# A change to a kernel

A Trainium2 kernel in Tile. Each change is traced through the code before it is run; then its result is given, and at the end why.

## The inputs

From the reference program:

~~~python
D_MODEL = 1024
BATCH = 1
SEQ = 256
DEPTH = 1
MIX_WIDTH = D_MODEL
HEAD_DIM = 64
A_WIDTH = D_MODEL // 4
B_WIDTH = D_MODEL // 2
C_WIDTH = D_MODEL // 4
A_HEADS = A_WIDTH // HEAD_DIM
B_HEADS = B_WIDTH // HEAD_DIM
C_GROUPS = C_WIDTH // HEAD_DIM
IN_COLS = 2 * A_WIDTH + 3 * B_WIDTH + 2 * C_WIDTH
CHUNK = 128
MOBA_BLOCK = 256
MOBA_TOPK = 3
Q_BLK = 64
CONV_WIDTH = 31
MEM_LEN = 256
X_HEADS = 4
X_HEAD_DIM = D_MODEL // X_HEADS
D_FF = 4 * D_MODEL
EPS = 1e-6
DEPTH_2 = 2
N_MIXERS = 3
GRID_W = 64
Q_BLOCK = 128
D_FF_2 = 2816
FFN_RES = 0.5
DIFF_HEAD_DIM = 64
DIFF_HEADS = D_MODEL // (2 * DIFF_HEAD_DIM)
ROPE_THETA = 500000.0
ROPE_DIMS = DIFF_HEAD_DIM // 4
NA_HEAD_DIM = 64
NA_HEADS = D_MODEL // NA_HEAD_DIM
NA_WIN_H = 8
NA_WIN_W = 16
GQA_HEAD_DIM = 64
GQA_Q_HEADS = D_MODEL // GQA_HEAD_DIM
GQA_KV_HEADS = GQA_Q_HEADS // 4
AXIAL_THETA = 10000.0
N_A = len(range(0, DEPTH_2, N_MIXERS))
N_B = len(range(1, DEPTH_2, N_MIXERS))
_drawn_inputs = setup_inputs
def setup_inputs(seed=0):
    out = dict(first_inputs(seed))
    for name, value in second_inputs(seed + 1).items():
        if name != "x":
            out[name + "_2"] = value
    return out
def setup_inputs(seed=0):
    import zlib
    import numpy as np
    out = dict(_drawn_inputs(seed))
    spreads = {}
    factors = {'gate_ln_g': 10.465,
     'gate_ln_b': 21.841,
     'b_s': 16.519,
     'conv_gn_b': 12.221,
     'na_rpb_2': 5.675,
     'b_dw': 3.172,
     'conv_gn_g': 2.922,
     'diff_lambda_2': 2.835}
    for name, (base, spread) in spreads.items():
        noise = np.random.default_rng([zlib.crc32(name.encode()), seed]).standard_normal(out[name].shape)
        drawn = base * np.exp(spread * noise) if base else spread * noise
        out[name] = __import__('jax').numpy.asarray(drawn.astype(out[name].dtype))
    for name, factor in factors.items():
        out[name] = (out[name] * factor).astype(out[name].dtype)
    return out
~~~

## The kernel

This version passes the check below. Parts that the changes do not touch are left out, as marked.

~~~python
import math
from contextlib import ExitStack, contextmanager
import numpy as np
import concourse.bass as bass
import concourse.tile as tile
from concourse import mybir
F32 = mybir.dt.float32
F32R = mybir.dt.float32r
AF = mybir.ActivationFunctionType
ALU = mybir.AluOpType
AX = mybir.AxisListType
SEQ = 256
D = 1024
KT = 8
EPS = 1e-6
BIG = 1e30
LAM_INIT = 0.8 - 0.6 * math.exp(-0.3 * 0)
LATE = 300
SIDE_TAPS = 6
PHASES = ["mix", "cross", "rffn", "s00", "diff", "s01", "s10", "na", "s11"]
GAINS = {
    "mix": (("pre_mix_g", 0), ("post_mix_g", 0), 1.0),
    "cross": (("pre_x_g", 0), ("post_x_g", 0), 1.0),
    "rffn": (("pre_ffn_g", 0), ("post_ffn_g", 0), 1.0),
    "s00": (("norm_g_2", 0, 0), ("norm_g_2", 0, 1), 0.5),
    "diff": (("norm_g_2", 0, 2), ("norm_g_2", 0, 3), 1.0),
    "s01": (("norm_g_2", 0, 4), ("norm_g_2", 0, 5), 0.5),
    "s10": (("norm_g_2", 1, 0), ("norm_g_2", 1, 1), 0.5),
    "na": (("norm_g_2", 1, 2), ("norm_g_2", 1, 3), 1.0),
    "s11": (("norm_g_2", 1, 4), ("norm_g_2", 1, 5), 0.5),
}
GAIN_ROWS = [("mem_g", 0)] + [GAINS[p][j] for p in PHASES for j in (0, 1)]
SWIGLU = {
    "s00": ("ffn1_wg_2", "ffn1_wu_2", "ffn1_wd_2", 0),
    "s01": ("ffn2_wg_2", "ffn2_wu_2", "ffn2_wd_2", 0),
    "s10": ("ffn1_wg_2", "ffn1_wu_2", "ffn1_wd_2", 1),
    "s11": ("ffn2_wg_2", "ffn2_wu_2", "ffn2_wd_2", 1),
}
def rows(name, k, c0=0, n=1024, idx=0):
    return ((name, idx, k, c0, n),)
def cols(name, c0, idx=0):
    return tuple((name, idx, k, c0, 128) for k in range(KT))
class Slots:
    def __init__(self, pool, name, n):
        self.pool, self.name = pool, name
        self.free = [f"{name}{i}" for i in range(n)]
        self.held = {}
        self.low = n
        self.count = 0
    def get(self, shape, dtype=F32):
        tag = self.free.pop(0)
        self.low = min(self.low, len(self.free))
        self.count += 1
        t = self.pool.tile(shape, dtype, name=f"{tag}_{self.count}", tag=tag, bufs=1)
        self.held[id(t)] = (t, tag)
        return t
    def put(self, *ts):
        for t in ts:
            self.free.append(self.held.pop(id(t))[1])
class Kernel:
    def __init__(self, ctx, tc, aps, specs, out, phases):
        self.tc, self.nc, self.aps, self.out = tc, tc.nc, aps, out
        self.specs, self.phases = specs, phases
        nc = self.nc
        con = ctx.enter_context(tc.tile_pool(name="con", bufs=1))
        big = ctx.enter_context(tc.tile_pool(name="big", bufs=1))
        psum = ctx.enter_context(tc.tile_pool(name="psum", bufs=1, space=bass.MemoryType.PSUM))
        self.con = con
        self.stat = ctx.enter_context(tc.tile_pool(name="stat", bufs=12))
        self.RAW = Slots(big, "raw", 4)
        self.WHL = Slots(big, "whl", 11)
        self.L = Slots(big, "big", 6)
        self.S = Slots(big, "sml", 19)
        self.B = Slots(psum, "bank", 8)
        self.x = con.tile([128, 2, D], F32, name="x")
        self.ident = con.tile([128, 128], F32, name="ident")
        self.mhalf = con.tile([128, 16], F32, name="mhalf")
        nc.vector.memset(self.mhalf, -0.5)
        self.klo = [con.tile([128, 2, SEQ], F32R, name=f"klo{i}") for i in range(3)]
        for t in self.klo:
            nc.gpsimd.memset(t[64:128, 0].bitcast(F32), 0.0)
            nc.gpsimd.memset(t[0:64, 1].bitcast(F32), 0.0)
        self.n_klo = 0
        self.n_dma = self.n_split = self.n_use = 0
        self.ready = {}
        self.flip = 0
        self.bg = []
        self.pend = None
        self.half_done = []
    def w_dma(self, most=1 << 30):
        while self.n_dma < min(len(self.specs), most) and self.RAW.free:
            t = self.RAW.get([128, 1024])
            self.nc.sync.dma_start(out=t, in_=self.aps["w"][self.n_dma])
            self.ready[self.n_dma] = t
            self.n_dma += 1
    def w_hi(self, n=1):
        for _ in range(n):
            i = self.n_split
            if i >= self.n_dma or not self.WHL.free:
                return
            raw = self.ready[i]
            t = self.WHL.get([128, 2, 1024], F32R)
            with self.later_by(LATE):
                self.nc.scalar.activation(out=t[:, 0], in_=raw, func=AF.Copy)
            self.half_done.append((i, raw, t))
            self.n_split += 1
    def w_lo(self):
        for i, raw, t in self.half_done:
            with self.later_by(LATE):
                self.nc.vector.tensor_sub(out=t[:, 1], in0=raw, in1=t[:, 0].bitcast(F32))
            self.RAW.put(raw)
            self.ready[i] = t
        self.half_done = []
        self.w_dma()
    @contextmanager
    def later_by(self, n):
        was = self.tc.cur_priority
        self.tc.cur_priority = was + n
        yield
        self.tc.cur_priority = was + 1
    def pump(self, n=1):
        for _ in range(n):
            self.w_hi()
            self.w_lo()
        self.background(3)
    def background(self, n):
        for _ in range(min(n, len(self.bg))):
            self.bg.pop(0)()
    def W(self, spec):
        assert self.specs[self.n_use] == spec, (self.n_use, self.specs[self.n_use], spec)
        self.w_lo()
        self.w_dma()
        while self.n_split <= self.n_use:
            was = self.n_split
            self.w_hi()
            self.w_lo()
            assert self.n_split > was, "no room for a weight piece"
        t = self.ready.pop(self.n_use)
        self.n_use += 1
        return t
    def done(self, p):
        self.WHL.put(p)
        self.pump(2 if len(self.WHL.free) > 2 else 1)
    def st(self, n=1):
        return self.stat.tile([128, 16], F32, name="st", tag="st")[:, :n]
    def mm3(self, out, ah, al, bh, bl, first, last):
        mm = self.nc.tensor.matmul
        mm(out, lhsT=ah, rhs=bh, start=first, stop=False)
        mm(out, lhsT=ah, rhs=bl, start=False, stop=False)
        mm(out, lhsT=al, rhs=bh, start=False, stop=last)
    def hilo(self, hi, lo, src):
        self.nc.scalar.activation(out=hi, in_=src, func=AF.Copy)
        self.nc.vector.tensor_sub(out=lo, in0=src, in1=hi.bitcast(F32))
    def table(self, func):
        self.nc.scalar.activation(out=self.st(), in_=self.mhalf[:, 0:1], func=func)
    def evac(self, out, src):
        self.flip ^= 1
        if self.flip:
            self.nc.scalar.activation(out=out, in_=src, func=AF.Copy)
        else:
            self.nc.vector.tensor_copy(out=out, in_=src)
    def rsqrt(self, out, ms, scale=None):
        n = ms.shape[-1]
        t = self.st(n)
        if scale is None:
            self.nc.gpsimd.tensor_scalar(out=t, in0=ms, scalar1=EPS, scalar2=None, op0=ALU.add)
        else:
            self.nc.gpsimd.tensor_scalar(
                out=t, in0=ms, scalar1=scale, scalar2=EPS, op0=ALU.mult, op1=ALU.add
            )
        self.nc.gpsimd.tensor_tensor(out=out, in0=t, in1=self.mhalf[:, :n], op=ALU.pow)
    def rsqrt2(self, out, a, b):
        t = self.st()
        self.nc.gpsimd.tensor_scalar(
            out=t, in0=a, scalar1=b, scalar2=EPS, op0=ALU.add, op1=ALU.add
        )
        self.nc.gpsimd.tensor_tensor(out=out, in0=t, in1=self.mhalf[:, :1], op=ALU.pow)
    def load_gain(self, row):
        g = []
        for j in range(2):
            t = self.S.get([128, 512])
            self.nc.sync.dma_start(out=t, in_=self.aps["gains"][GAIN_ROWS.index(row), :, 512 * j : 512 * j + 512])
            g.append(t)
        return g
    def gains_for(self, ph):
        i = self.phases.index(ph)
        self.post_g = self.load_gain(GAINS[ph][1])
        self.pre_g = self.load_gain(GAINS[self.phases[i + 1]][0]) if i + 1 < len(self.phases) else None
    def pre_vec(self, half, ss, gain, src=None):
        nc = self.nc
        src = self.x if src is None else src
        r = self.st()
        self.rsqrt2(r, ss[:, 0:1], ss[:, 1:2])
        h = []
        for j in range(2):
# ... lines 196 to 199 left out
            )
            h.append(t)
        return h
    def squares(self, half, src=None):
        src = self.x if src is None else src
        ss = self.st(2)
        junk = self.S.get([128, 512])
        for j in range(2):
            self.nc.scalar.activation(
                out=junk, in_=src[:, half, 512 * j : 512 * j + 512], func=AF.Square,
                scale=1.0 / 32, accum_out=ss[:, j : j + 1],
            )
        self.S.put(junk)
        return ss
    def chain(self, half, acc, factor, dst):
        nc = self.nc
        ss, s2 = self.st(2), self.st(2)
        r = self.st()
        yg = []
        for j in range(2):
            t = self.S.get([128, 512])
            yg.append(t)
            junk = self.S.get([128, 512])
            nc.scalar.activation(
                out=junk, in_=acc[j], func=AF.Square, scale=1.0 / 32, accum_out=ss[:, j : j + 1]
            )
            nc.vector.scalar_tensor_tensor(
# ... lines 227 to 234 left out
        for j in range(2):
            xs = self.x[:, half, 512 * j : 512 * j + 512]
            nc.vector.scalar_tensor_tensor(
                out=xs, in0=yg[j], scalar=r, in1=xs, op0=ALU.mult, op1=ALU.add
            )
            if self.pre_g is None:
                nc.sync.dma_start(
                    out=self.out[128 * half : 128 * half + 128, 512 * j : 512 * j + 512], in_=xs
                )
            else:
                nc.scalar.activation(
                    out=yg[j], in_=xs, func=AF.Square, scale=1.0 / 32, accum_out=s2[:, j : j + 1]
                )
        self.S.put(*yg)
        if half:
            self.S.put(*self.post_g)
        self.w_lo()
        if self.pre_g is None:
            return
        yield
# ... lines 255 to 257 left out
        yield
        if not dst:
            dst.extend(self.new_feat())
        for j in range(2):
# ... lines 262 to 264 left out
    def to_feat(self, half, h, dst):
        for j in range(2):
            self.feat4(half, h[j], dst[j])
        self.S.put(*h)
    def feat4(self, half, src, dst, n=4, k0=0):
        b = self.B.get([128, 512])
        for c in range(n):
            self.nc.tensor.transpose(b[:, 128 * c : 128 * c + 128], src[:, 128 * c : 128 * c + 128], self.ident)
        s = b[:, : 128 * n].rearrange("p (k t) -> p k t", k=n)
        sl = slice(128 * half, 128 * half + 128)
        self.hilo(dst[:, k0 : k0 + n, 0, sl], dst[:, k0 : k0 + n, 1, sl], s)
        self.B.put(b)
    def feat_both(self, src, dst, n, k0):
        b = self.B.get([128, 512])
        for c in range(n):
            for half in range(2):
                o = 256 * c + 128 * half
                self.nc.tensor.transpose(b[:, o : o + 128], src(half)[:, 128 * c : 128 * c + 128], self.ident)
        s = b[:, : 256 * n].rearrange("p (k t) -> p k t", k=n)
        self.hilo(dst[:, k0 : k0 + n, 0], dst[:, k0 : k0 + n, 1], s)
        self.B.put(b)
    def new_feat(self):
        return [self.L.get([128, 4, 2, SEQ], F32R) for _ in range(2)]
    def kt(self, ft, k, half=None):
        t = ft[k // 4]
        sl = slice(0, SEQ) if half is None else slice(128 * half, 128 * half + 128)
        return t[:, k % 4, 0, sl], t[:, k % 4, 1, sl]
    def tok_piece(self, acc, lhs, p, first, last):
        for j in range(2):
            self.tok_half(acc, lhs, p, j, first, last)
    def tok_half(self, acc, lhs, p, j, first, last):
        c = slice(512 * j, 512 * j + 512)
        self.mm3(acc[j], lhs[0], lhs[1], p[:, 0, c], p[:, 1, c], first, last)
    def feat_cols(self, out, p, ft):
        for k in range(KT):
            c = slice(128 * k, 128 * k + 128)
            xh, xl = self.kt(ft, k)
            self.mm3(out, p[:, 0, c], p[:, 1, c], xh, xl, k == 0, k == KT - 1)
    def feat_wide(self, out, p, ft):
        mm = self.nc.tensor.matmul
        for k in range(KT):
            c = slice(128 * k, 128 * k + 128)
            x = ft[k // 4][:, k % 4].rearrange("p a t -> p (a t)")
            if k < KT - 1:
                mm(out, lhsT=p[:, 0, c], rhs=x, start=k == 0, stop=False)
            mm(out[:, :SEQ], lhsT=p[:, 1, c], rhs=x[:, :SEQ], start=False, stop=False)
            if k == KT - 1:
                mm(out, lhsT=p[:, 0, c], rhs=x, start=False, stop=True)
    def add_parts(self, out, b):
        self.nc.scalar.activation(out=out, in_=b[:, SEQ:], func=AF.Copy)
        self.nc.vector.tensor_tensor(out=out, in0=out, in1=b[:, :SEQ], op=ALU.add)
        self.B.put(b)
    def piece_pass(self, acc, x, p, part, first, last):
        for j in range(2):
            c = slice(512 * j, 512 * j + 512)
            self.nc.tensor.matmul(acc[j], lhsT=x, rhs=p[:, part, c], start=first, stop=last)
    def xstage(self, ft, specs, each, mid=None, early=None):
        ps = []
        for half in range(2):
# ... lines 324 to 343 left out
    def step(self):
        if self.pend is not None:
            next(self.pend, None)
# ... lines 347 to 359 left out
        for n, (first, lhs, get, after) in enumerate(lag1):
# ... lines 361 to 374 left out
    def later(self, spec):
        cell = []
        def get():
            if not cell:
                cell.append(self.W(spec))
            return cell[0]
        return get
    def ffn(self, ph, ft):
# ... lines 383 to 395 left out
        plan, LAG = self.ffn_plan(nf, nch, relu)
        hid = {}
        tok = {}
        def hid_of(f):
            if f // 4 not in hid:
                hid[f // 4] = self.L.get([128, 4, 2, SEQ], F32R)
            return hid[f // 4]
        def each(half, b):
            ts = []
            if relu:
# ... lines 406 to 418 left out
        def chunk(half):
            for j, t in enumerate(tok[half]):
                self.feat4(half, t, hid_of(4 * j))
                self.S.put(t)
# ... lines 423 to 469 left out
    def hk(self, hid, f, half):
        t = hid[f // 4]
        sl = slice(128 * half, 128 * half + 128)
        return t[:, f % 4, 0, sl], t[:, f % 4, 1, sl]
    @staticmethod
    def ffn_plan(nf, nch, relu):
        LAG = 7
        step = 2 if relu else 1
        ups = [list(range(f, f + step)) for f in range(nch, nf, step)]
        plan, d = [], 0
# ... lines 480 to 490 left out
        rest = list(range(d, total))
        if rest:
            plan.append(([], rest))
        return plan, LAG
    def values(self, ft, specs, mid=None):
        v = self.L.get([128, 2, D])
        def each(half, acc):
            for j in range(2):
                self.evac(v[:, half, 512 * j : 512 * j + 512], acc[j])
            self.B.put(*acc)
        self.xstage(ft, specs, each, mid)
        return v
    def value_parts(self, ft, specs, mid=None):
        v = [self.L.get([128, 2, D], F32R) for _ in range(2)]
        def each(half, acc):
            for j in range(2):
                c = slice(512 * j, 512 * j + 512)
                self.hilo(v[0][:, half, c], v[1][:, half, c], acc[j])
            self.B.put(*acc)
        self.xstage(ft, specs, each, mid)
        return v
    def scale_rows(self, e, sm, r):
        self.nc.vector.reciprocal(out=r, in_=sm)
        for half in range(2):
            self.nc.vector.tensor_scalar(
                out=e[:, half], in0=e[:, half], scalar1=r[:, half : half + 1], scalar2=None, op0=ALU.mult
            )
    def turn_parts(self, e):
        b = self.B.get([128, 512])
        for kt in range(2):
            for half in range(2):
                c = 256 * kt + 128 * half
                self.nc.tensor.transpose(b[:, c : c + 128], e[:, half, 128 * kt : 128 * kt + 128], self.ident)
        self.S.put(e)
        t = [self.S.get([128, 512], F32R) for _ in range(2)]
        self.hilo(t[0], t[1], b)
        self.B.put(b)
        return t
    def weigh(self, out, v, t, c):
        for kt in range(2):
            q = slice(256 * kt, 256 * kt + 256)
            self.mm3(out, v[0][:, kt, c], v[1][:, kt, c], t[0][:, q], t[1][:, q], kt == 0, kt == 1)
    def qk_parts(self, qsrc, ksrc, scale):
# ... lines 534 to 550 left out
        return q, k, kl
    def qk_product(self, out, parts, x, c):
        q, k, kl = parts
        n = out.shape[-1]
        self.nc.tensor.matmul(out, lhsT=q[:, x, c], rhs=k[:, x, 0:n], start=True, stop=False)
        self.nc.tensor.matmul(out, lhsT=q[:, x, c], rhs=kl[:, x, 0:n], start=False, stop=True)
    def hilo_scaled(self, hi, lo, src, scale):
        self.nc.scalar.activation(out=hi, in_=src, func=AF.Copy, scale=scale)
        self.nc.vector.scalar_tensor_tensor(
            out=lo, in0=src, scalar=scale, in1=hi.bitcast(F32), op0=ALU.mult, op1=ALU.subtract
        )
    def turn(self, e):
        b = self.B.get([128, 512])
        for kt in range(2):
            for half in range(2):
                c = 256 * kt + 128 * half
                self.nc.tensor.transpose(b[:, c : c + 128], e[:, half, 128 * kt : 128 * kt + 128], self.ident)
        self.S.put(e)
        t = self.S.get([128, 512])
        self.evac(t, b)
        self.B.put(b)
        return t
    def out_items(self, name, ot, idx=0):
        items = []
        for k in range(KT):
            get = self.later(rows(name, k, idx=idx))
            after = (lambda k=k: self.L.put(ot[k // 4])) if k % 4 == 3 else None
            items.append((k == 0, lambda half, k=k: self.kt(ot, k, half), get, after))
        return items
    def out_part(self, acc, items):
        for first, lhs, get, _ in items:
            self.tok_piece(acc, lhs(0), get(), first, False)
            self.pump()
    def out_rest(self, acc, items):
        for first, lhs, get, after in items:
            self.tok_piece(acc, lhs(1), get(), first, False)
            self.WHL.put(get())
            if after is not None:
                after()
            self.pump()
    def new_acc(self):
        return [self.B.get([128, 512]) for _ in range(2)]
    def na(self, ft):
        nc = self.nc
        NH = 16
# ... lines 596 to 598 left out
        def load_bias(h):
            if h < NH:
                t = self.S.get([128, 2, SEQ])
                nc.sync.dma_start(out=t, in_=self.aps["na_bias"][h])
                bias[h] = t
        pb = {}
        def proj(j, part):
            if j >= NH // 2:
                return
            if part == 0:
                pb[j] = self.B.get([128, 512])
            p = self.W(cols(w, 1024 * part + 128 * j))
            self.feat_cols(pb[j][:, 256 * part : 256 * part + 256], p, ft)
            if part == 1:
                b = pb.pop(j)
                qk[j] = self.qk_parts(b[:, 0:SEQ], b[:, SEQ:], 0.125)
                self.B.put(b)
            self.done(p)
# ... lines 617 to 655 left out
        items = self.out_items("na_w_out_2", ot)
        acc = None
        def mid():
            load_bias(0)
            proj(0, 0)
            proj(0, 1)
            load_bias(1)
            self.table(AF.Exp)
# ... lines 664 to 684 left out
    def diff(self, ft):
        nc = self.nc
        NH = 8
        w = "diff_w_in_2"
        CT = self.S.get([128, 2, SEQ])
        ST = self.S.get([128, 2, SEQ])
# ... lines 691 to 695 left out
        def proj(h, part):
# ... lines 697 to 716 left out
            self.done(p)
        def parts(h):
            t = qk[h]
            qk[h] = self.qk_parts(t[:, 0:SEQ], t[:, SEQ:], 1.0)
            self.S.put(t)
# ... lines 722 to 780 left out
        def normalise(h):
            b, r, f, t = av.pop(h)
            nc.vector.tensor_tensor(out=f, in0=f, in1=r, op=ALU.mult)
            for half in range(2):
                nc.vector.scalar_tensor_tensor(
                    out=t[:, half], in0=b[:, half, 0:128], scalar=f[:, half : half + 1], in1=sg,
                    op0=ALU.mult, op1=ALU.mult,
                )
            self.B.put(b)
            o[h] = t
        def turn_o(h):
            if ot[h // 4] is None:
                ot[h // 4] = self.L.get([128, 4, 2, SEQ], F32R)
            t = o.pop(h)
            self.feat_both(lambda half: t[:, half], ot[h // 4], 1, h % 4)
            self.S.put(t)
        items = self.out_items("diff_w_out_2", ot)
        acc = None
        def consts():
            for t, n in ((CT, "rope_c"), (ST, "rope_s"), (lv, "lam"), (sg, "subln")):
                nc.sync.dma_start(out=t, in_=self.aps[n])
            nc.vector.tensor_tensor(out=lv[:, 0::2], in0=lv[:, 0::2], in1=lv[:, 1::2], op=ALU.mult)
            nc.vector.tensor_reduce(out=neglam[:, 0:2], in_=lv[:, 0::2], axis=AX.X, op=ALU.add)
            nc.scalar.activation(out=neglam[:, 0:2], in_=neglam[:, 0:2], func=AF.Exp)
            nc.vector.tensor_sub(out=neglam[:, 2:3], in0=neglam[:, 1:2], in1=neglam[:, 0:1])
            nc.vector.tensor_scalar(out=neglam[:, 3:4], in0=neglam[:, 2:3], scalar1=-LAM_INIT, scalar2=None, op0=ALU.add)
            nc.vector.tensor_scalar(out=sg, in0=sg, scalar1=1.0 - LAM_INIT, scalar2=None, op0=ALU.mult)
            self.S.put(lv)
        neglam = self.con.tile([128, 4], F32, name="neglam")
        def mid():
            consts()
            proj(0, 0)
            proj(0, 1)
# ... lines 814 to 853 left out
    def mem_load(self):
        self.mem = self.L.get([128, 2, D])
        self.nc.sync.dma_start(out=self.mem, in_=self.aps["mem"].rearrange("(h p) d -> p h d", p=128))
        self.mem_g = self.load_gain(("mem_g", 0))
# ... lines 858 to 897 left out
    def cross(self, ft):
        nc = self.nc
        NH = 4
# ... lines 901 to 951 left out
        def value_half(h):
            vp[h] = [self.S.get([128, 2, 256], F32R) for _ in range(2)]
            self.hilo(vp[h][0], vp[h][1], v[:, :, 256 * h : 256 * h + 256])
        def apply(h):
            b = self.B.get([128, 2, SEQ])
            t, w = pt.pop(h), vp.pop(h)
            for dt in range(2):
                self.weigh(b[:, dt], w, t, slice(128 * dt, 128 * dt + 128))
            self.S.put(*t, *w)
            if ot[h // 2] is None:
                ot[h // 2] = self.L.get([128, 4, 2, SEQ], F32R)
            k = slice(2 * (h % 2), 2 * (h % 2) + 2)
            self.hilo(ot[h // 2][:, k, 0], ot[h // 2][:, k, 1], b)
            self.B.put(b)
        items = self.out_items("w_xo", ot)
# ... lines 967 to 997 left out
    def mix(self, ft):
        nc = self.nc
        NH = 8
        S = self.S
# ... lines 1002 to 1005 left out
        bst = self.con.tile([128, 4], F32, name="bst")
        dw = self.con.tile([128, 2, 32], F32, name="dw")
        vt, zg, vn = {}, {}, {}
        y = self.L.get([128, 2, D])
        def consts(*pairs):
            for t, n in pairs:
                nc.sync.dma_start(out=t, in_=self.aps[n])
        def each(half, acc):
            z = S.get([128, 512])
            nc.scalar.activation(out=z, in_=acc[0], func=AF.Gelu)
# ... lines 1016 to 1050 left out
        side = S.get([128, 2, SEQ])
        pads = []
        def mid():
            glu(0)
            self.mem_load()
        def early():
            consts((lng, "gate_ln"), (dw, "dw"), (bst, "b_st"), (wst, "w_st"), (tri, "tri"))
        def tap(ct, j):
            src = pads[ct][:, j : j + SEQ]
            if j > SIDE_TAPS:
                nc.vector.scalar_tensor_tensor(
                    out=cv[:, ct], in0=src, scalar=dw[:, ct, j : j + 1], in1=cv[:, ct],
                    op0=ALU.mult, op1=ALU.add,
                )
            else:
                nc.vector.tensor_scalar(
                    out=cv[:, ct], in0=src, scalar1=dw[:, ct, j : j + 1], scalar2=dw[:, ct, 31:32],
                    op0=ALU.mult, op1=ALU.add,
                )
# ... lines 1070 to 1092 left out
        def side_tap(_, j):
            t = S.get([128, 2, SEQ]) if j else side
            for ct in range(2):
                nc.scalar.activation(
                    out=t[:, ct], in_=pads[ct][:, j : j + SEQ], func=AF.Copy, scale=dw[:, ct, j : j + 1]
                )
            if j:
                nc.gpsimd.tensor_tensor(out=side, in0=side, in1=t, op=ALU.add)
                S.put(t)
# ... lines 1102 to 1133 left out
        def load_bias(h):
            if h < NH:
                t = S.get([128, 384])
                nc.sync.dma_start(out=t, in_=self.aps["alibi"][h])
                bias[h] = t
        def proj(j, part):
            if j >= NH // 2:
                return
            if part == 0:
                pb[j] = self.B.get([128, 512])
            p = self.W(cols("w_in", 512 + 512 * part + 128 * j))
            self.feat_cols(pb[j][:, 256 * part : 256 * part + 256], p, ft)
            if part == 1:
                b = pb.pop(j)
                qk[j] = self.qk_parts(b[:, 0:SEQ], b[:, SEQ:], -0.125)
                self.B.put(b)
            self.done(p)
        span = (slice(0, 128), slice(128, 384))
        prod = (slice(0, 128), slice(256, 512))
# ... lines 1153 to 1178 left out
        def turn(h):
            e = e_t.pop(h)
            b = self.B.get([128, 512])
            for c in range(3):
                nc.tensor.transpose(b[:, 128 * c : 128 * c + 128], e[:, 128 * c : 128 * c + 128], self.ident)
            S.put(e)
            t = S.get([128, 384])
            self.evac(t, b[:, 0:384])
            self.B.put(b)
            pt[h] = t
        def apply(h):
            if h % 4 == 0:
                av[h // 4] = self.B.get([128, 512])
            t = pt.pop(h)
            for c, (half, kt) in enumerate(((0, 0), (1, 0), (1, 1))):
                o = 256 * half + 64 * (h % 4)
                nc.tensor.matmul(
                    av[h // 4][:, o : o + 64], lhsT=t[:, 128 * c : 128 * c + 128],
                    rhs=vt[kt][:, 64 * h : 64 * h + 64], start=c < 2, stop=c != 1,
                )
            S.put(t)
        def normalise(g):
            r = self.st(8)
            nc.vector.reciprocal(out=r, in_=sums.pop(g))
            b = av.pop(g)
            for half in range(2):
                nc.vector.tensor_tensor(
                    out=y[:, half, 256 + 256 * g : 512 + 256 * g].rearrange("p (h d) -> p h d", h=4),
                    in0=b[:, 256 * half : 256 * half + 256].rearrange("p (h d) -> p h d", h=4),
                    in1=r[:, 4 * half : 4 * half + 4].unsqueeze(2).to_broadcast([128, 4, 64]),
                    op=ALU.mult,
                )
            self.B.put(b)
        ot = [None, None]
        items = self.out_items("w_out", ot)
# ... lines 1214 to 1260 left out
        ot[1] = self.L.get([128, 4, 2, SEQ], F32R)
        self.feat_both(lambda half: y[:, half, 512:768], ot[1], 2, 0)
        self.out_part(acc[0], items[4:6])
        for half in range(2):
# ... lines 1265 to 1269 left out
    def mem_pieces(j):
        return [
            (("w_xkv", 0, 2 * q, 1024 + 512 * j, 512), ("w_xkv", 0, 2 * q + 1, 1024 + 512 * j, 512))
            for q in range(4)
        ]
    @staticmethod
    def stream(phases):
        s = []
        for ph in phases:
            if ph == "rffn":
                s += [rows("w_ff1", k) for k in range(KT)]
                plan, LAG = Kernel.ffn_plan(32, 8, True)
                for ups, downs in plan:
                    s += [cols("w_ff1", 128 * f) for f in ups]
                    s += [rows("w_ff2", f) for f in downs]
                s += [rows("w_ff2", f) for f in range(32 - LAG, 32)]
            elif ph in SWIGLU:
                wg, wu, wd, i = SWIGLU[ph]
                s += [((wg, i, k, 0, 512), (wu, i, k, 0, 512)) for k in range(KT)]
                plan, LAG = Kernel.ffn_plan(22, 4, False)
                for ups, downs in plan:
                    for f in ups:
                        s += [cols(wg, 128 * f, i), cols(wu, 128 * f, i)]
                    s += [rows(wd, f, idx=i) for f in downs]
                s += [rows(wd, f, idx=i) for f in range(22 - LAG, 22)]
            elif ph in ("na", "diff"):
                w = ph + "_w_in_2"
                s += [rows(w, k, 2048) for k in range(KT)]
                for j in range(8):
                    s += [cols(w, 128 * j), cols(w, 1024 + 128 * j)]
                s += [rows(ph + "_w_out_2", k) for k in range(KT)]
            elif ph == "cross":
                if "mix" not in phases:
                    s += Kernel.mem_pieces(0) + Kernel.mem_pieces(1)
                q = [[cols("w_xq", 256 * h + 128 * d) for d in range(2)] for h in range(4)]
                k = [[cols("w_xkv", 256 * h + 128 * d) for d in range(2)] for h in range(4)]
                s += k[0] + k[1] + q[0] + k[2] + q[1] + k[3] + q[2] + q[3]
                s += [rows("w_xo", k) for k in range(KT)]
            else:
                s += [(("w_in", 0, k, 0, 512), ("w_in", 0, k, 1536, 512)) for k in range(KT)]
                for ct in range(2):
                    s += [cols("w_in", 2048 + 128 * ct), cols("w_in", 2304 + 128 * ct)]
                for j in range(4):
                    s += [cols("w_in", 512 + 128 * j), cols("w_in", 1024 + 128 * j)]
                s += Kernel.mem_pieces(0) + Kernel.mem_pieces(1)
                s += [rows("w_out", k) for k in range(KT)]
        return s
    def run(self):
        nc = self.nc
        def load_x(half):
            for j in range(2):
                c = slice(512 * j, 512 * j + 512)
                nc.sync.dma_start(
                    out=self.x[:, half, c], in_=self.aps["x"][128 * half : 128 * half + 128, c]
                )
        load_x(0)
        nc.sync.dma_start(out=self.ident, in_=self.aps["ident"])
        g = self.load_gain(GAINS[self.phases[0]][0])
        self.w_dma(3)
        load_x(1)
        self.w_dma()
        ft = self.new_feat()
        h0 = self.pre_vec(0, self.squares(0), g)
        self.pump()
        self.to_feat(0, h0, ft)
        def rest():
            h1 = self.pre_vec(1, self.squares(1), g)
            self.S.put(*g)
            yield
            for j in range(2):
                self.feat4(1, h1[j], ft[j])
                self.S.put(h1[j])
                yield
        self.pend = rest()
        self.mt = None
        for ph in self.phases:
            ft = self.ffn(ph, ft) if ph == "rffn" or ph in SWIGLU else getattr(self, ph)(ft)
def arrays_for(inputs, phases):
    a = {k: np.asarray(v) for k, v in inputs.items()}
    specs = Kernel.stream(phases)
    w = np.empty((len(specs), 128, 1024), np.float32)
    for i, blocks in enumerate(specs):
        c = 0
        for name, idx, k, c0, n in blocks:
            w[i, :, c : c + n] = a[name][idx, 128 * k : 128 * k + 128, c0 : c0 + n]
            c += n
    gains = np.empty((len(GAIN_ROWS), 128, D), np.float32)
    for i, (name, *idx) in enumerate(GAIN_ROWS):
        gains[i] = a[name][tuple(idx)][None, :]
    arr = {
        "x": np.ascontiguousarray(a["x"][0]),
        "w": w,
        "gains": gains,
        "ident": np.eye(128, dtype=np.float32),
    }
    rep = lambda t: np.ascontiguousarray(np.broadcast_to(t, (128,) + t.shape))
    if "cross" in phases or "mix" in phases:
        arr["mem"] = np.ascontiguousarray(a["mem"][0])
    if "mix" in phases:
# ... lines 1369 to 1372 left out
        arr["tri"] = np.ascontiguousarray(
            np.broadcast_to(np.triu(np.ones((128, 128), np.float32))[:, None], (128, 4, 128))
        )
        taps = np.concatenate([a["w_dw"][0], a["b_dw"]], axis=0)
        arr["dw"] = np.ascontiguousarray(taps.reshape(32, 2, 128).transpose(2, 1, 0))
        arr["alibi"] = alibi_const()
    if "diff" in phases:
        arr["rope_c"], arr["rope_s"] = rope_const()
        arr["lam"] = rep(a["diff_lambda_2"][0])
        arr["subln"] = rep(a["diff_subln_2"][0])
    if "na" in phases:
        arr["na_bias"] = window_bias(a["na_rpb_2"][0])
    return specs, arr
def alibi_const():
    t = np.arange(128)
    b = np.empty((8, 128, 384), np.float32)
    for h in range(8):
        slope = 2.0 ** -(h + 1)
        for half, sl in ((0, slice(0, 128)), (1, slice(128, 384))):
            keys = np.arange(128 * half + 128)
            dist = (t + 128 * half)[:, None] - keys[None, :]
            b[h, :, sl] = np.where(dist >= 0, slope * dist, BIG)
    return b
def rope_const():
    inv = np.float32(500000.0) ** (-np.arange(0, 16, 2, dtype=np.float32) / np.float32(16))
    ang = np.arange(SEQ, dtype=np.float32)[None, :] * inv.astype(np.float32)[:, None]
    c = np.ones((64, SEQ), np.float64)
    s = np.zeros((64, SEQ), np.float64)
    c[0:8] = c[8:16] = np.cos(ang.astype(np.float64))
    s[8:16] = np.sin(ang.astype(np.float64))
    s[0:8] = -s[8:16]
    out = []
    for t in (c, s):
        t = np.concatenate([t, t], axis=0).astype(np.float32)
        out.append(np.ascontiguousarray(np.stack([t * np.float32(0.125), t], axis=1)))
    return out
def window_bias(rpb):
    kh, kw, gw = 8, 16, 64
    tok = np.arange(SEQ)
    r, c = tok // gw, tok % gw
    start = np.clip(c - kw // 2, 0, gw - kw)
    dr = r[None, :] - r[:, None] + kh - 1
    dc = c[None, :] - c[:, None] + kw - 1
    ok = (c[None, :] >= start[:, None]) & (c[None, :] < start[:, None] + kw)
    t = np.where(ok, rpb[:, dr, np.where(ok, dc, 0)], np.float32(-BIG))
    return np.ascontiguousarray(t.reshape(-1, 2, 128, SEQ).transpose(0, 2, 1, 3))
def build(tc, aps, specs, out, phases):
    with ExitStack() as ctx:
        k = Kernel(ctx, tc, aps, specs, out, phases)
        k.run()
        return k
def kernel(**inputs):
    import concourse.bacc as bacc
    from concourse.bass_utils import run_bass_kernel_spmd
    specs, arr = arrays_for(inputs, PHASES)
    nc = bacc.Bacc("TRN2", target_bir_lowering=False, num_devices=1)
    aps = {
        k: nc.dram_tensor(f"in_{k}", v.shape, mybir.dt.from_np(v.dtype), kind="ExternalInput").ap()
        for k, v in arr.items()
    }
    out = nc.dram_tensor("out_x", (SEQ, D), F32, kind="ExternalOutput").ap()
    with tile.TileContext(nc) as tc:
        build(tc, aps, specs, out, PHASES)
    r = run_bass_kernel_spmd(nc, [{f"in_{k}": v for k, v in arr.items()}], core_ids=[0])
    return r.results[0]["out_x"].reshape(1, SEQ, D)
~~~

## The check

Each version is built for the chip and then run in the instruction-level simulator with its race detector on. The run must end, and the outputs must be finite and agree with the reference within bounds. A version can fail by a data race, a semaphore race, a deadlock, NaN or inf, wrong values, a read of memory that it has not written, or a refusal by the build. The simulator fills memory that was never written with NaN and refuses most reads of bytes that still belong to an earlier tile. Tile gives a tile its slot at its first write; tiles of one tag take their slots in the order in which the code first writes them, while other ready work may be reordered; a deadlock over slots is found when the kernel is built.

## Change 1, to the kernel above

~~~diff
--- before.py
+++ after.py
@@ -40,33 +40,246 @@
     return ((name, idx, k, c0, n),)
 def cols(name, c0, idx=0):
     return tuple((name, idx, k, c0, 128) for k in range(KT))
+class View:
+    def __init__(self, tile, parts, ids, steps):
+        self.tile, self.parts, self.ids, self.steps = tile, parts, ids, steps
+    @property
+    def shape(self):
+        return [self.parts[1] - self.parts[0], *self.ids.shape]
+    def _with(self, parts, ids, name, *a, **k):
+        return View(self.tile, parts, ids, self.steps + ((name, a, k),))
+    def __getitem__(self, idx):
+        idx = idx if isinstance(idx, tuple) else (idx,)
+        lo, hi, _ = idx[0].indices(self.parts[1] - self.parts[0])
+        p = (self.parts[0] + lo, self.parts[0] + hi)
+        return self._with(p, self.ids[idx[1:]], "__getitem__", idx)
+    def rearrange(self, how, **sizes):
+        left, right = (side.split() for side in how.replace("(", " ( ").replace(")", " ) ").split("->"))
+        def groups(side):
+            out, inside = [], None
+            for w in side:
+                if w == "(":
+                    inside = []
+                elif w == ")":
+                    out.append(inside)
+                    inside = None
+                elif inside is not None:
+                    inside.append(w)
+                else:
+                    out.append([w])
+            return out[1:]
+        known = dict(sizes)
+        for g, n in zip(groups(left), self.ids.shape):
+            rest = [w for w in g if w not in known]
+            if rest:
+                known[rest[0]] = n // math.prod(known[w] for w in g if w in known)
+        shape = [math.prod(known[w] for w in g) for g in groups(right)]
+        return self._with(self.parts, self.ids.reshape(shape), "rearrange", how, **sizes)
+    def bitcast(self, dtype):
+        return self._with(self.parts, self.ids, "bitcast", dtype)
+    def unsqueeze(self, axis):
+        return self._with(self.parts, np.expand_dims(self.ids, axis - 1), "unsqueeze", axis)
+    def to_broadcast(self, shape):
+        return self._with(self.parts, np.broadcast_to(self.ids, shape[1:]), "to_broadcast", shape)
+    def real(self):
+        v = self.tile.real()
+        for name, a, k in self.steps:
+            v = getattr(v, name)(*a, **k)
+        return v
+    def cells(self):
+        cols = np.unique(self.ids // 64).tolist()
+        return [(p, c) for p in range(self.parts[0] // 32, (self.parts[1] + 31) // 32) for c in cols]
+class Tile:
+    def __init__(self, make, shape, before=None, psum=False):
+        self.make, self.before, self.psum = make, before, psum
+        self.made = None
+        self.users = []
+        self.last = {}
+        ids = np.arange(math.prod(shape[1:])).reshape(shape[1:])
+        self.view = View(self, (0, shape[0]), ids, ())
+    def real(self):
+        if self.made is None:
+            self.made = self.make()
+        return self.made
+class Step:
+    def __init__(self, n, engine, call, args, kw):
+        self.n, self.engine, self.call, self.args, self.kw = n, engine, call, args, kw
+        self.rank = n
+        self.preds = set()
+        self.succs = []
+        self.start = self.end = None
+class Engine:
+    def __init__(self, plan, name, nc):
+        self.plan, self.name, self.nc = plan, name, nc
+    def __getattr__(self, op):
+        def record(*args, **kw):
+            return self.plan.add(self.name, op, getattr(self.nc, op), args, kw)
+        return record
+class Plan:
+    COST = {"ACT": (165, 0.87), "DVE": (155, 1.04), "POOL": (150, 2.25)}
+    SEEN = {"PE": 60, "ACT": 38, "DVE": 38, "POOL": 90, "SP": 30}
+    OVERLAP = {"ACT": 105, "DVE": 85, "POOL": 0}
+    BYTES_PER_NS = 270.0
+    LANDING = 1750
+    TABLES = {"Exp": 1, "Silu": 2, "Gelu": 3, "Sigmoid": 4}
+    def __init__(self, nc):
+        self.steps = []
+        self.offset = 0
+        for attr, name in (("tensor", "PE"), ("scalar", "ACT"), ("vector", "DVE"), ("gpsimd", "POOL"), ("sync", "SP")):
+            setattr(self, attr, Engine(self, name, getattr(nc, attr)))
+    def add(self, engine, op, call, args, kw):
+        s = Step(len(self.steps), engine, call, args, kw)
+        s.op = op
+        s.rank += self.offset
+        if op in ("matmul", "transpose", "memset", "stream_shuffle"):
+            outs, ins = [args[0]], list(args[1:]) + list(kw.values())
+        else:
+            outs = [kw[k] for k in ("out", "accum_out") if k in kw]
+            ins = list(args) + [v for k, v in kw.items() if k not in ("out", "accum_out")]
+        outs = [v for v in outs if isinstance(v, View)]
+        ins = [v for v in ins if isinstance(v, View)]
+        s.size = max([v.ids.size for v in outs + ins] or [0])
+        s.psum = any(v.tile.psum for v in ins)
+        s.sbuf2 = sum(not v.tile.psum and v.ids.size > 64 for v in ins) > 1
+        s.rows = outs[0].shape[0] if outs else 128
+        for v in outs + ins:
+            t = v.tile
+            if not t.users and t.before is not None:
+                s.preds.update(t.before.users)
+                t.before.users, t.before.last = [], {}
+                t.before = None
+        for views, write in ((ins, False), (outs, True)):
+            for v in views:
+                for c in v.cells():
+                    w, rs = v.tile.last.get(c, (None, []))
+                    if w is not None:
+                        s.preds.add(w)
+                    if write:
+                        s.preds.update(rs)
+                        v.tile.last[c] = (s, [])
+                    else:
+                        v.tile.last[c] = (w, rs + [s])
+                if not v.tile.users or v.tile.users[-1] is not s:
+                    v.tile.users.append(s)
+        s.preds.discard(s)
+        self.steps.append(s)
+    def cost(self, s):
+        if s.engine == "PE":
+            n = s.args[0].ids.size
+            if s.op == "transpose":
+                return 110
+            x = s.kw["rhs"]
+            wide = x.tile.dtype == F32 or any(k == "bitcast" and a[0] == F32 for k, a, _ in x.steps)
+            return 2 * max(n * 0.833 + 10, 108) if wide else max(n / 2.4 + 13.4, 110)
+        fixed, each = self.COST[s.engine]
+        d = fixed + each * s.size
+        if s.engine == "ACT" and "accum_out" in s.kw:
+            d += 190
+        if s.op in ("tensor_scalar", "tensor_copy") and s.engine == "DVE" and not s.psum:
+            d = 110 + 0.9 * s.size
+        if s.engine == "POOL" and s.kw.get("op") == ALU.pow:
+            d = 450 + 130 * s.size
+        return d
+    def order(self):
+        import heapq
+        for s in self.steps:
+            s.left = len(s.preds)
+            s.ready = 0.0
+            for p in s.preds:
+                p.succs.append(s)
+        free = dict.fromkeys(self.SEEN, 0.0)
+        soon = {e: [] for e in free}
+        now = {e: [] for e in free}
+        queue = 0.0
+        table = None
+        for s in self.steps:
+            if not s.left:
+                heapq.heappush(soon[s.engine], (0.0, s.rank, s.n))
+        done = 0
+        while done < len(self.steps):
+            best = None
+            for e in free:
+                if now[e]:
+                    t = free[e]
+                elif soon[e]:
+                    t = max(free[e], soon[e][0][0])
+                else:
+                    continue
+                if best is None or t < best[0]:
+                    best = (t, e)
+            t, e = best
+            while soon[e] and soon[e][0][0] <= t:
+                _, rank, n = heapq.heappop(soon[e])
+                heapq.heappush(now[e], (rank, n))
+            s = self.steps[heapq.heappop(now[e])[1]]
+            s.start = t
+            if e == "SP":
+                size = s.kw["out"].ids.size * s.rows * 4 if isinstance(s.kw["out"], View) else 1 << 18
+                free[e] = t + 430
+                queue = max(queue, t + 430) + size / self.BYTES_PER_NS
+                s.end = queue + self.LANDING
+            else:
+                d = self.cost(s)
+                if e == "ACT":
+                    f = self.TABLES.get(getattr(s.kw["func"], "name", str(s.kw["func"]).split(".")[-1]))
+                    if f is not None and f != table:
+                        d += 1290
+                        table = f
+                s.end = t + d
+                free[e] = s.end - self.OVERLAP.get(e, 0)
+                if e == "PE":
+                    s.end += 163
+            for q in s.succs:
+                at = free[e] if q.engine == e and e == "PE" else s.end + self.SEEN[q.engine]
+                q.ready = max(q.ready, at)
+                q.left -= 1
+                if not q.left:
+                    heapq.heappush(soon[q.engine], (q.ready, q.rank, q.n))
+            done += 1
+    def issue(self):
+        self.order()
+        real = lambda v: v.real() if isinstance(v, View) else v
+        for s in sorted(self.steps, key=lambda s: (s.start, s.n)):
+            s.call(*[real(v) for v in s.args], **{k: real(v) for k, v in s.kw.items()})
+class Fixed:
+    def __init__(self, pool):
+        self.pool = pool
+    def tile(self, shape, dtype, name):
+        t = Tile(lambda: self.pool.tile(shape, dtype, name=name), shape)
+        t.dtype = dtype
+        return t.view
 class Slots:
     def __init__(self, pool, name, n):
         self.pool, self.name = pool, name
         self.free = [f"{name}{i}" for i in range(n)]
         self.held = {}
+        self.last = {}
         self.low = n
         self.count = 0
     def get(self, shape, dtype=F32):
         tag = self.free.pop(0)
         self.low = min(self.low, len(self.free))
         self.count += 1
-        t = self.pool.tile(shape, dtype, name=f"{tag}_{self.count}", tag=tag, bufs=1)
-        self.held[id(t)] = (t, tag)
-        return t
+        make = lambda n=self.count: self.pool.tile(shape, dtype, name=f"{tag}_{n}", tag=tag, bufs=1)
+        t = Tile(make, shape, self.last.get(tag), self.name == "bank")
+        t.dtype = dtype
+        self.last[tag] = t
+        self.held[id(t.view)] = (t.view, tag)
+        return t.view
     def put(self, *ts):
         for t in ts:
             self.free.append(self.held.pop(id(t))[1])
 class Kernel:
     def __init__(self, ctx, tc, aps, specs, out, phases):
-        self.tc, self.nc, self.aps, self.out = tc, tc.nc, aps, out
+        self.nc, self.aps, self.out = Plan(tc.nc), aps, out
         self.specs, self.phases = specs, phases
         nc = self.nc
         con = ctx.enter_context(tc.tile_pool(name="con", bufs=1))
         big = ctx.enter_context(tc.tile_pool(name="big", bufs=1))
         psum = ctx.enter_context(tc.tile_pool(name="psum", bufs=1, space=bass.MemoryType.PSUM))
-        self.con = con
-        self.stat = ctx.enter_context(tc.tile_pool(name="stat", bufs=12))
+        self.con = Fixed(con)
+        con = self.con
+        self.stat = Slots(big, "st", 28)
         self.RAW = Slots(big, "raw", 4)
         self.WHL = Slots(big, "whl", 11)
         self.L = Slots(big, "big", 6)
@@ -114,10 +327,10 @@
         self.w_dma()
     @contextmanager
     def later_by(self, n):
-        was = self.tc.cur_priority
-        self.tc.cur_priority = was + n
+        was = self.nc.offset
+        self.nc.offset = was + n
         yield
-        self.tc.cur_priority = was + 1
+        self.nc.offset = was
     def pump(self, n=1):
         for _ in range(n):
             self.w_hi()
@@ -142,7 +355,9 @@
         self.WHL.put(p)
         self.pump(2 if len(self.WHL.free) > 2 else 1)
     def st(self, n=1):
-        return self.stat.tile([128, 16], F32, name="st", tag="st")[:, :n]
+        t = self.stat.get([128, 8])
+        self.stat.put(t)
+        return t[:, :n]
     def mm3(self, out, ah, al, bh, bl, first, last):
         mm = self.nc.tensor.matmul
         mm(out, lhsT=ah, rhs=bh, start=first, stop=False)
@@ -1419,7 +1634,10 @@
 def build(tc, aps, specs, out, phases):
     with ExitStack() as ctx:
         k = Kernel(ctx, tc, aps, specs, out, phases)
+        E = mybir.EngineType
         k.run()
+        with tc.manual_schedule(engines={E.PE, E.Activation, E.DVE, E.Pool, E.SP}):
+            k.nc.issue()
         return k
 def kernel(**inputs):
     import concourse.bacc as bacc
~~~

### Trace

1. Diff in order.
   - New `View`/`Tile`: symbolic tiles that record slices as steps plus an `ids` array. `cells()` names blocks of 32 partitions by 64 elements.
   - New `Step`/`Engine`/`Plan`: every `nc.<engine>` call is recorded, gets predecessors in `add`, a modelled start in `order`, and is emitted in `issue`.
   - `Fixed` wraps pool `con`. `Slots.get` returns a symbolic view and remembers the previous holder of the tag as `before`.
   - The stat pool goes from 12 buffers of [128,16] to 28 tags `st0..st27` of [128,8] in `big`.
   - `later_by` changes a rank offset. `st()` gets a tag and puts it back at once.
   - `build` issues the plan inside `tc.manual_schedule` over all five engines.

2. Space. The visible `con` tiles are klo 6144, x 8192, ident 512, mhalf 64, dw 256, bst 16 and neglam 16, which is 15200 bytes. RAW is 16384, WHL 90112, L 49152 and S 38912. The sum is 209760. The old stat adds 768 (210528) and the new stat adds 28 × 32 = 896 (210656). The Trainium skill's SBUF page gives about 208 KiB usable. Growth is 128 bytes, so about 2,100 remain on the visible tiles. PSUM stays at 8 banks.

3. Stat rotation. `st()` puts the tag before the tile is used. Could an old user be recorded after the new tile's first use? 28 tags rotate over a long distance, so this is unlikely. The width 8 covers the visible largest request, `self.st(8)` in `normalise`. Requests in left-out lines are not judged.

4. View arithmetic.
   - `"p (k t) -> p k t"` with k=4 on 512 ids: `t` = 512//4 = 128, shape [4,128].
   - `"p a t -> p (a t)"` on (2,256): 2 and 256, merged to 512.
   - `r[:, 0:4].unsqueeze(2)`: ids (4,) become (4,1), then broadcast to (4,64).
   - `t[64:128, 0].bitcast(F32)`: parts (64,128), 256 ids.
   - `put` finds `id(t.view)`, the same object that `get` returned.
   These all hold.

5. Does `issue` keep each recorded predecessor first? A successor's `ready` is `s.end + SEEN`, or `free[e]` on PE, and both exceed `s.start` because each cost is positive. A step is popped only when its ready time is at most t. The sort by `(s.start, s.n)` therefore keeps every recorded edge.

6. Are the edges inside one tile complete? Inputs join the reader list, and outputs add the writer and the readers: `preds.update(rs)`, then `last[c] = (s, [])`. In-place operands add the step itself, which `s.preds.discard(s)` removes. Pointer scalars and `accum_out` are Views and are seen. A matmul chain on one output stays ordered through the cell's last writer. Closed for RAW, WAR and WAW within a tile.

7. Are the edges between two tiles of one tag complete? The code is
   `if not t.users and t.before is not None: s.preds.update(t.before.users)`, followed by `t.before = None`. Only the first recorded user of the new tile gets the old holder's users. Run `turn_parts` by hand:
   - Transpose 1 writes columns 0:128, cells 0 and 1 of each partition group. `t.users` is empty, so it takes all users of the bank's old tile.
   - Transpose 2 writes columns 128:256, cells 2 and 3. `t.users` now holds transpose 1 and `before` is None. Its cells have no writer, so its only predecessor is whoever wrote `e`.
   - Transposes 3 and 4 (cells 4 to 7) are the same.
   Transposes 2 to 4 therefore have no edge to the old holder and none to transpose 1. `feat4` and `feat_both` have the same shape.

8. Does another path order the later cells? For WHL it does: the low part reads `t[:, 0]`, so it follows the first user. For RAW, one DMA writes the whole tile. For `acc[j]`, each matmul writes the full 512 columns. For the transpose banks nothing does. The heap then decides: when transpose 1 waits for the bank, `now["PE"]` holds transpose 2 as soon as `e` is ready, and it is popped. Rank orders ready steps only.

9. When does the bank bind? Banks rotate first-in first-out over 8 tags. A `pb[j]` bank has users that wait for weights; one 512 KiB piece costs 524288/270 ≈ 1940 ns in `queue`. A later transpose group whose `e` depends on earlier heads can inherit such a bank while its source is already complete. Transpose 2 then gets a start below that of the old tile's remaining matmuls or evacuation. The exact head needs lines in `na`, `diff`, `cross` and `mix` that are left out (score, proj, qk_parts), so the collision is likely but not computed here.

10. Consequence if it binds. `issue` calls `real()` at transpose 2, which makes the new tile and writes it first. Its slot needs the release of the old tile, which depends on all of that tile's accessors. If one of those is a matmul placed later in PE's fixed order, PE waits at transpose 2 for an instruction behind it on its own queue. Inside the manual schedule nothing moves it, so that is a slot deadlock found at the build. If only an ACT or DVE read remains, Tile's wait can still be met.

11. Accumulation groups. The Trainium skill's PSUM page says a first matmul clears written-bits over the whole 2 KiB bank in its quadrants. `cells()` separates columns 0:256 from 256:512. In `feat_cols` on `pb[j]`, part 1's start has no edge to part 0's open group. Can it slip in? Part 0 needs the low half of its piece from DVE, and part 1 needs the high half of the next piece, whose DMA lands about 1.9 µs later, so this usually stays ordered. In `qk_product` the second matmul needs `kl`; two outputs in one bank could interleave as start, start, accumulate, accumulate, and the first sum would be overwritten. The order of q, k and kl in `qk_parts` is left out, so this stays a possible wrong value.

12. DMA. Output stores read `xs` as a recorded View, and their DRAM regions are disjoint. `cost` is never applied to SP steps. The `isinstance(s.kw["out"], View)` test covers DRAM outputs. Closed.

13. Weighing. Edges within a tile are sound, space holds, and every recorded edge survives the sort. The missing piece is the old-holder edge for every user after the first, seen in all multi-transpose banks. If the bank is the binding resource once with PE work left on its old tile, the build meets a deadlock before any value exists. The written-bit interleave ranks second, since it shows only in a run. Both depend on modelled times, so a pass remains possible. The forecast is a deadlock over a PSUM bank slot.

Verdict before the run: it deadlocks (chance of passing: 40 in 100).

### Result

The version deadlocked.

~~~text
DeadlockException: Deadlock detected!
Tile sml5_42_519 (needed by I-520, InstActivation from kernel.py::243) is waiting for a slot of tag 'sml5' of pool 'big' (bufs=1); all of that tag's slots are held by sml5_6_116.
Tile raw3_20_579 (needed by I-580, InstDMACopy from kernel.py::243) is waiting for a slot of tag 'raw3' of pool 'big' (bufs=1); all of that tag's slots are held by raw3_16_424.
If the tiles on a line above must be live at the same time, raise bufs= for their tag or give some of them another tag.
  line 1652, in kernel: with tile.TileContext(nc) as tc:
~~~

## Trying a fix

Step 7 found it. Here the slot is SBUF: activation I-520 claims `sml5_42_519` while `sml5_6_116` holds `sml5`, likely the second activation of a split tile such as `side_tap`'s. The blocked `raw3_20_579` behind `raw3_16_424` likely follows from it. Every user needs the old-holder edges.

~~~diff
--- before.py
+++ after.py
@@ -95,4 +95,5 @@
         self.made = None
         self.users = []
+        self.old = []
         self.last = {}
         ids = np.arange(math.prod(shape[1:])).reshape(shape[1:])
@@ -146,7 +147,8 @@
             t = v.tile
             if not t.users and t.before is not None:
-                s.preds.update(t.before.users)
+                t.old = t.before.users
                 t.before.users, t.before.last = [], {}
                 t.before = None
+            s.preds.update(t.old)
         for views, write in ((ins, False), (outs, True)):
             for v in views:
~~~

Each step on a tile now follows all recorded users of the tag's former holder, whichever of its writes comes first. All edges point to earlier recorded steps, so no cycle arises, and space is unchanged. The open risk is step 11: `cells()` still lets two accumulation groups of one PSUM bank interleave, for instance the two halves in `apply` of `cross`, which would give wrong values once the build succeeds. Chance of passing: 54 in 100.

The patched version stopped with an error in the simulator.

~~~text
RuntimeError: I-745: start=True matmul into bank4_19_742 clears the has_written bits of its PSUM bank on partitions 0-127 while an accumulation group is still open there (no stop=True yet): that group's next start=False matmul would overwrite its partial sums instead of accumulating
~~~

### A second try, on top of the first

The first fault is gone: no slot error remains, and the simulator now reaches a fault that the deadlock hid, the one of step 11. Matmul I-745 carries `start=True` into `bank4_19_742` while another group is open in that bank. `cells()` divides a bank into 64-column cells, so columns 0:256 and 256:512 share none, and a second group's start has no edge to the first group's end. The first group can wait for a low part from DVE while the second's high part is ready; the heap then pops the second's start. That I-745 comes from `feat_cols` or `qk_product` is only likely; `weigh` in `apply` of `cross` has the same shape. This repair orders by what a start clears, the bank in its quadrants. One place, `cells()`, covers every caller.

~~~diff
--- before.py
+++ after.py
@@ -88,5 +88,5 @@
         return v
     def cells(self):
-        cols = np.unique(self.ids // 64).tolist()
+        cols = [0] if self.tile.psum else np.unique(self.ids // 64).tolist()
         return [(p, c) for p in range(self.parts[0] // 32, (self.parts[1] + 31) // 32) for c in cols]
 class Tile:
~~~

Every write to a bank's quadrant now follows the previous recorded write there, so groups recorded one after another stay whole; the printed callers finish one group in a bank before they start the next. Reads of one half are ordered against writes of the other as well. Edges still point backwards only, and space is unchanged. What remains is a fault in left-out lines or a stat tile used long after its `put`. Chance of passing: 77 in 100.

The patched version passed the check.

The pass confirms the two hunks together; the first try's run had already shown that the `t.old` hunk clears the slot deadlock, and the patched version was not run on a chip. Both faults are cured for the check. One-cell banks add edges beyond those a start needs, which gives up reordering between bank halves. "All recorded users of the tag's former holder" fails for a holder with no users: `t.old` is then empty, a place to mend. That I-745 came from `feat_cols` or `qk_product` was a guess resting on left-out lines.

## Why change 1 failed

Two rules decide the case. A user that first touches a part of a reused slot has to follow all users of the last holder that was used. A matmul with `start=True` clears the written-bits of its whole bank in the quadrants it writes, so it has to follow the end of any group open there.

Before the change Tile saw each call as it was made and chose the order with its own slot waits, and the TensorE order it chose passed the check. `manual_schedule` emits the order of `order()` instead, which knows only the recorded edges.

On a chip. The build stops while the instructions are being ordered, so no program exists and nothing reaches a chip.

The trace in hindsight. Steps 7 and 11 decided it: step 7 for the deadlock, step 11 for the fault behind it. Step 11 rated the interleaving of groups as a possible wrong value; the first try's run bore it out, as an error that the simulator raised at the start, without naming the head or the function.

Step 13 is false on the place: "a deadlock over a PSUM bank slot"; the message names a slot of pool `big`, which is SBUF. Step 7 is false in "its only predecessor is whoever wrote `e`": each transpose also reads `self.ident`, so that load is a predecessor too. The sums in step 2 recount correctly.

Step 9's bank collision was a guess resting partly on left-out lines, and no run shows it. Step 8 looked for unprotected tiles but passed over the split tiles of `S`, such as the one that `side_tap` writes in two activations.

To carry over. When a change replaces Tile's ordering with a recorded plan, check that every user that first touches a part of a reused slot, not only the tile's first user, follows the users of the earlier holders, on SBUF tiles written in parts as well as on PSUM banks. Then check that each matmul with `start` follows the end of the group open in its bank, since the clear reaches past the columns that it writes.
